# A change to a kernel

A Trainium2 kernel in Tile. Each change is traced through the code before it is run; then its result is given, and at the end why.

## The inputs

From the reference program:

~~~python
D_MODEL = 2048
BATCH = 1
SEQ = 512
DEPTH = 1
CHUNK = 64
PLE_DIM = 256
EPS = 1e-6
ATT_HEAD_DIM = 64
ATT_WIDTH = D_MODEL // 2
ATT_HEADS = ATT_WIDTH // ATT_HEAD_DIM
BAND_CHUNKS = 9
MAX_REL_DIST = 256
GLA_HEADS = 4
GLA_WIDTH = D_MODEL // 2
GLA_DV = GLA_WIDTH // GLA_HEADS
GLA_KEY_WIDTH = GLA_WIDTH // 2
GLA_DK = GLA_KEY_WIDTH // GLA_HEADS
GLA_GATE_RANK = 16
GLA_GATE_TAU = 16.0
MIX_WIDTH = ATT_WIDTH + GLA_WIDTH
IN_SPLITS = (ATT_WIDTH, ATT_WIDTH, ATT_WIDTH,
             GLA_KEY_WIDTH, GLA_KEY_WIDTH,
             GLA_WIDTH, GLA_WIDTH,
             GLA_GATE_RANK)
IN_PROJ_WIDTH = sum(IN_SPLITS)
D_FF = 5632
CONV_WIDTH = 3
kernel_name = "hybrid_chunked_attn_gla_convffn_ple"
_drawn_inputs = setup_inputs
def setup_inputs(seed: int = 0) -> dict:
    key = jax.random.key(seed)
    ks = jax.random.split(key, 20)
    f32 = jnp.float32
    def nrm(k, shape, scale):
        return jax.random.normal(k, shape, f32) * scale
    def gain(k, shape):
        return 1.0 + 0.05 * jax.random.normal(k, shape, f32)
    return {
        "x": nrm(ks[0], (BATCH, SEQ, D_MODEL), 1.0),
        "p": nrm(ks[1], (DEPTH, BATCH, SEQ, PLE_DIM), 1.0),
        "norm_mix_w": gain(ks[2], (DEPTH, D_MODEL)),
        "w_in": nrm(ks[3], (DEPTH, D_MODEL, IN_PROJ_WIDTH), D_MODEL ** -0.5),
        "att_rel_bias": nrm(ks[4], (DEPTH, ATT_HEADS, 2 * MAX_REL_DIST + 1), 0.3),
        "w_gla_gate_up": nrm(ks[5], (DEPTH, GLA_GATE_RANK, GLA_KEY_WIDTH), GLA_GATE_RANK ** -0.5),
        "b_gla_gate": nrm(ks[6], (DEPTH, GLA_KEY_WIDTH), 0.5),
        "gla_norm_w": gain(ks[7], (DEPTH, GLA_DV)),
        "w_out": nrm(ks[8], (DEPTH, MIX_WIDTH, D_MODEL), MIX_WIDTH ** -0.5),
        "norm_ffn_w": gain(ks[9], (DEPTH, D_MODEL)),
        "w_ffn_up": nrm(ks[10], (DEPTH, D_MODEL, 2 * D_FF), D_MODEL ** -0.5),
        "w_ffn_conv": nrm(ks[11], (DEPTH, CONV_WIDTH, 2 * D_FF), CONV_WIDTH ** -0.5),
        "b_ffn_conv": nrm(ks[12], (DEPTH, 2 * D_FF), 0.02),
        "w_ffn_down": nrm(ks[13], (DEPTH, D_FF, D_MODEL), D_FF ** -0.5),
        "norm_ple_w": gain(ks[14], (DEPTH, D_MODEL)),
        "w_ple_gate": nrm(ks[15], (DEPTH, D_MODEL, D_MODEL), D_MODEL ** -0.5),
        "w_ple_proj": nrm(ks[16], (DEPTH, PLE_DIM, D_MODEL), PLE_DIM ** -0.5),
        "final_norm_w": gain(ks[17], (D_MODEL,)),
    }
def setup_inputs(seed=0):
    import zlib
    import numpy as np
    out = dict(_drawn_inputs(seed))
    spreads = {}
    factors = {'gla_norm_w': 2.707, 'b_ffn_conv': 4.21, 'norm_ple_w': 21.289, 'att_rel_bias': 3.219}
    for name, (base, spread) in spreads.items():
        noise = np.random.default_rng([zlib.crc32(name.encode()), seed]).standard_normal(out[name].shape)
        drawn = base * np.exp(spread * noise) if base else spread * noise
        out[name] = __import__('jax').numpy.asarray(drawn.astype(out[name].dtype))
    for name, factor in factors.items():
        out[name] = (out[name] * factor).astype(out[name].dtype)
    return out
~~~

## The kernel

This version passes the check below. Parts that the changes do not touch are left out, as marked.

~~~python
from contextlib import ExitStack
import concourse.bass as bass
import concourse.tile as tile
from concourse import mybir
from concourse.masks import make_identity
from concourse._compat import with_exitstack
F32 = mybir.dt.float32
F32R = mybir.dt.float32r
I32 = mybir.dt.int32
AF = mybir.ActivationFunctionType
ALU = mybir.AluOpType
P = 128
T = 512
D = 2048
KD = D // P
CHUNK = 64
NCH = T // CHUNK
TT = T // P
EPS = 1e-6
DFF = 5632
FB = DFF // P
CHUNKS = (16, 14, 14)
TAU = 16.0
NEG = -1.0e30
OPS = ("R11", "R21", "R22", "N1", "T3", "N2", "T4")
PRODUCTS = {"P1": ("L11", "R11", "A"), "P2": ("L12", "R21", "B"), "P6": ("S2", "N2", "A"), "P5": ("S1", "N1", "C"),
            "P7": ("S3", "T3", "A"), "P3": ("S4", "R22", "C"), "P4": ("L22", "T4", "A"),
            "PP": ("L11", None, None)}
PLAIN = ("P1", "P2", "P6", "P5", "P7", "P3", "P4")
HALVES = ("P1", "P2", "P6", "P7", "P4", "P5", "P3")
RINGS = {"wr": ("r0", "r1", "r2"), "w": ("w0", "w1", "w2")}
# ... lines 32 to 38 stand in the diff
def encoder_block(ctx: ExitStack, tc: tile.TileContext, A, out):
    nc = tc.nc
    PSUM = bass.MemoryType.PSUM
    cp = ctx.enter_context(tc.tile_pool(name="const", bufs=1))
    tp = ctx.enter_context(tc.tile_pool(name="tmp", bufs=1))
    pg = ctx.enter_context(tc.tile_pool(name="pages", bufs=1))
    dp = ctx.enter_context(tc.tile_pool(name="dram", bufs=1, space=bass.MemoryType.DRAM))
    pctx = ExitStack()
    pm = pctx.enter_context(tc.tile_pool(name="pm", bufs=4, space=PSUM))
    pa = pctx.enter_context(tc.tile_pool(name="pa", bufs=4, space=PSUM))
    class InOrder:
        def __init__(self, engine):
            self.engine, self.on = engine, False
        def __getattr__(self, name):
            f = getattr(self.engine, name)
            def call(*args, **kw):
                ins = f(*args, **kw)
                if self.on:
                    tc.keep_in_program_order(ins)
                return ins
            return call
    vec, act, ten = InOrder(nc.vector), InOrder(nc.scalar), InOrder(nc.tensor)
    ident = cp.tile([P, P], F32, name="ident")
    make_identity(nc, ident)
    ones = cp.tile([P, P], F32, name="ones")
    nc.gpsimd.memset(ones, 1.0)
    columns = cp.tile([P, 4 * KD + 8], F32, name="cols")
    cols, epst, warm = columns[:, :4 * KD + 6], columns[:, 4 * KD + 6:4 * KD + 7], columns[:, 4 * KD + 7:]
# ... lines 67 to 83 left out
    def page(ring, name, dt=F32, shape=(P, 1024)):
        tags = rings[ring]
        i = counts.get(ring, 0)
        counts[ring] = i + 1
        tag = tags[i % len(tags)]
        return page_pool(tag).tile(list(shape), dt, tag=tag, name=name)
    late = []
    def page_pool(tag):
        return late[0] if tag in LATE else pg
# ... lines 93 to 97 left out
    def wtile(src, name, parts=1, between=None):
        n = src.shape[1]
        raw = page("wr", name + "_r")
        both = page("w", name + "_s", F32R, SPLIT)
        hi, lo = both[:, 48:1072], both[:, 1072:2096]
        w = n // parts
        for i in range(parts):
# ... lines 105 to 107 left out
            nc.sync.dma_start(raw[:, c], src[:, c])
# ... lines 109 to 111 left out
    def split(dst, src):
        nc.scalar.activation(dst[:, 0, :], src, AF.Copy)
        nc.vector.tensor_tensor(dst[:, 1, :], src, dst[:, 0, :].bitcast(F32), ALU.subtract)
    def split_scaled(dst, src, col):
        nc.scalar.activation(dst[:, 0, :], src, AF.Copy, scale=col)
        nc.vector.scalar_tensor_tensor(dst[:, 1, :], src, col, dst[:, 0, :].bitcast(F32), ALU.mult, ALU.subtract)
    def sq_acc(src, first, cl=slice(0, T)):
        if first:
            act.activation(acc[:, cl], src, AF.Square)
        else:
            s = tp.tile([P, T], F32, tag="sq", name="sq")[:, cl]
            act.activation(s, src, AF.Square)
            vec.tensor_tensor(acc[:, cl], acc[:, cl], s, ALU.add)
    def rstd_tok(parts, n, dst):
        nt = parts[0].shape[1] // P
        ms = psum_aux("ms")
        for t in range(nt):
            for i, sumsq in enumerate(parts):
# ... lines 130 to 171 left out
    def place(kt, half):
        t = first[kt // 4] if half and kt < 8 else front.x["R11" if kt < 8 else "R22" if half else "R21", kt % 8 // 4]
# ... lines 174 to 182 left out
    def vproj(src, c, evict, begins=False, between=None):
        ps = [psum_mm(f"v{c}_{t}") for t in range(TT)]
        for kp in range(KD // 2):
            xs = []
            if begins and kp > 0:
                xs.append(load_input(2 * kp))
            hi, lo = wtile(src[c, kp], f"wv{c}_{kp}", 2 if begins and kp < 2 else 1,
                           (lambda: xs.append(load_input(0))) if begins and kp == 0 else None)
            if begins:
                xs.append(load_input(2 * kp + 1))
                sq_acc(xs[0], kp == 0)
                sq_acc(xs[1], False)
                if kp == KD // 2 - 1:
                    first_stats()
            if between is not None:
                between(kp)
            for j in range(2):
                kt = 2 * kp + j
                wh = hi[:, j * T:(j + 1) * T]
                wl = lo[:, j * T:(j + 1) * T]
                for t in range(TT):
                    x = place(kt, t // 2)
                    sl = slice(t % 2 * P, t % 2 * P + P)
                    nc.tensor.matmul(ps[t], x[:, 0, sl], wh, start=kt == 0, stop=False)
                    nc.tensor.matmul(ps[t], x[:, 0, sl], wl, start=False, stop=False)
                    nc.tensor.matmul(ps[t], x[:, 1, sl], wh, start=False, stop=kt == KD - 1)
        for t in range(TT):
            evict(t, ps[t])
    def first_stats():
        rstd_tok([acc], D, rtok)
        nc.scalar.activation(rb, rstd_bc(rtok), AF.Copy)
    xa, xb = [], []
    def scratch(name, shape):
        return dp.tile(list(shape), F32, name=name)
# ... lines 217 to 232 stand in the diff
        vec.tensor_tensor(ops["T3"], b1, a1, ALU.subtract)
        store("T3")
        vec.scalar_tensor_tensor(ops["N2"], ops["N1"], -1.0, b1, ALU.mult, ALU.subtract)
        store("N2")
        vec.scalar_tensor_tensor(ops["T4"], ops["N2"], -1.0, b0, ALU.mult, ALU.subtract)
        store("T4")
        return ops
    X_TAGS = [(op, g) for op in ("R11", "R21", "N2", "N1", "T3", "R22", "T4") for g in range(2)]
    def xtile(op, g, name, dt=F32R):
        pool = xa[0] if X_TAGS.index((op, g)) < 6 else xb[0]
        return pool.tile([P, 2, 1024], dt, tag=f"{op}{g}", name=name)
    mixd = operand_scratch("mix", 8)
    ppd = scratch("ppd", (8, 2, P, T))
    nbank = [0]
    aux_tags = ["b4", "b5", "b6", "b7"]
    def aux_bank(name):
        nbank[0] += 1
        return pp_.tile([P, T], F32, tag=aux_tags[nbank[0] % len(aux_tags)], name=name)
    class Stage:
        def __init__(self, name, units, kb, xd, weights, after, sums, edge, last=PLAIN, begin=None, begin_at=0,
                     chained=False, pace=None, late=(), single=False, groups=None, head=None):
            head = head or edge
            self.name, self.kb, self.xd, self.weights, self.after = name, kb, xd, weights, after
            self.begin, self.begin_at, self.pace, self.late = begin, begin_at, pace, late
            self.chained, self.tail, self.quarter = chained, [None, None], None
            self.n = (4, kb - 4 - 2 * chained)
            self.x = {}
            n = len(units)
            self.units = [Unit(self, u, last if i >= n - 2 else PLAIN, head if i < 2 else edge if i >= n - 2 else sums)
                          for i, u in enumerate(units)]
            for i in range(n):
                self.units[i].pos = i
            if single:
                self.groups = [[self.units[i] for i in g] for g in groups or [(i,) for i in range(n)]]
                return
            self.units[0].first = True
            for i in range(2):
                self.units[i].head = i
                self.units[n - 2 + i].last = i
            self.groups = [self.units[:2]] + [[u] for u in self.units[2:-2]] + [self.units[-2:]]
        def load(self, op, g):
# ... lines 274 to 276 left out
            nc.sync.dma_start(t[:, 1, :w].bitcast(F32), self.xd[op, g][:, :w])
        def split(self, op, g, body=True, tails=(0, 1)):
# ... lines 279 to 284 left out
            if self.chained and g == 1:
                for i in tails:
                    c, src = slice(512 + 256 * i, 768 + 256 * i), self.tail[i][op]
                    act.activation(t[:, 0, c], src, AF.Copy)
                    vec.tensor_tensor(t[:, 1, c], src, t[:, 0, c].bitcast(F32), ALU.subtract)
# ... lines 290 to 292 left out
    class Unit:
        def __init__(self, stage, u, order, sums):
            self.stage, self.u, self.order, self.sums = stage, u, order, sums
            self.first, self.head, self.last = False, None, None
# ... lines 297 to 314 left out
    def memory_sums(unit):
        n = unit.stage.kb * P
        w = lambda q: unit.stage.weights(unit.u, q)
        for q in ("S1", "S2", "S3", "S4"):
            in_memory[unit, q] = dp.tile([P, n], F32, name=f"{unit.stage.name}{unit.u}{q}")
        S = lambda q: in_memory[unit, q]
        def first(q, src):
            tc.keep_in_program_order(nc.sync.dma_start(S(q), src, max_dma_last_dim=n))
        def added(q, src):
            tc.keep_in_program_order(nc.gpsimd.dma_start(S(q), src, accum_op=ALU.add, max_dma_last_dim=n))
        return [lambda: first("S1", w("L21")), lambda: added("S1", w("L22")), lambda: first("S3", w("L21")),
                lambda: first("S2", S("S1")), lambda: added("S2", w("L11")), lambda: added("S3", w("L11")),
                lambda: first("S4", S("S2")), lambda: added("S4", w("L12"))]
    def retire(tag):
        if tag in free:
            free.remove(tag)
        else:
            retired.append(tag)
    def release(tag):
        if tag in retired:
            retired.remove(tag)
        else:
            free.append(tag)
            issue()
    def raw_page(unit, name):
        unit.tag[name] = free.pop(0)
        t = page_pool(unit.tag[name]).tile([P, 1024], F32, tag=unit.tag[name], name=name.lower())
        unit.w[name] = t
# ... lines 343 to 346 left out
    def issue():
        kept, i = 0, 0
        while i < len(wanted):
# ... lines 350 to 359 left out
            src = lambda q: unit.stage.weights(unit.u, q)
            if name[0] == "L" or unit.sums == "mem":
                src = src if name[0] == "L" else lambda q: in_memory[unit, q]
                d = nc.sync.dma_start(t, src(name))
                if unit.stage is stages[-1] and unit.last is not None:
                    tc.keep_in_program_order(d)
            else:
                nc.sync.dma_start(t, src("L21"))
                nc.gpsimd.dma_start(t, src("L22" if name == "S1" else "L11"), accum_op=ALU.add)
# ... lines 369 to 405 left out
    def prep_high(i, own=None):
        if i >= len(steps):
            return None
        unit, prod = steps[i]
# ... lines 410 to 426 left out
        else:
            both = page("w", "wsplit", F32R, SPLIT)
            at = SHIFT.get(unit.kind, 3)
            hi, lo = both[:, at:at + 1024], both[:, at + 1024:at + 2048]
        act.activation(hi[:, :n], raw[:, :n], AF.Copy)
        unit.w[prod] = hi, lo
# ... lines 433 to 438 left out
    banks = [f"b{i}" for i in range(3)]
# ... lines 440 to 442 left out
    def product(unit, prod, between={}):
# ... lines 444 to 472 left out
    def value_collect(unit, prod):
# ... lines 474 to 478 left out
        if unit.lead.left[b] == 0:
            banks.append(tag)
        quarter, sign = QUARTERS[prod]
        s, h = int(quarter[1]) - 1, int(quarter[2]) - 1
        if h not in unit.pages:
            unit.pages[h] = page("x" if h else "u", "vo").rearrange("p (j f) -> p j f", j=2)
        for j in range(2):
            dst, src = unit.pages[h][:, j, s * 256:s * 256 + 256], t[:, j * 256:j * 256 + 256]
            r = (rtok if sign > 0 else gla["minus"])[:, 2 * h + j:2 * h + j + 1]
            if quarter not in unit.have:
                act.activation(dst, src, AF.Copy, scale=r)
            else:
                vec.scalar_tensor_tensor(dst, src, r, dst, ALU.mult, ALU.add)
# ... lines 492 to 494 left out
    def collect(unit, prod):
# ... lines 496 to 503 left out
        if unit.left[b] == 0:
            banks.append(tag)
        if unit.o is None:
            unit.o = page("u", "u").rearrange("p (s t) -> p s t", s=2)
# ... lines 508 to 521 left out
    gd = [operand_scratch(f"g{i}", n // 2) for i, n in enumerate(CHUNKS)]
    x3d = scratch("x3d", (8, P, 2, T))
    def load_x(src, unit):
        unit.xs = page("c", "xs").rearrange("p (s t) -> p s t", s=2)
        nc.sync.dma_start(unit.xs, src[unit.u])
# ... lines 527 to 529 left out
    def squares(unit, at, c=slice(0, T)):
        def square(s):
            if unit.first and s == 0:
                act.activation(acc[:, c], unit.xs[:, s, c], AF.Square)
            else:
                sqt[unit, s] = tp.tile([P, T], F32, tag="sq", name="sq")[:, c]
                act.activation(sqt[unit, s], unit.xs[:, s, c], AF.Square)
        def add(s):
            if (unit, s) in sqt:
                vec.tensor_tensor(acc[:, c], acc[:, c], sqt[unit, s], ALU.add)
        return [(at + i, k, lambda f=f, s=s: f(s)) for i, k, f, s in ((0, 2, square, 0), (1, 1, add, 0), (1, 2, square, 1),
                                                                      (2, 1, add, 1))]
    sqt = {}
    def weighted(col, unit):
        m = unit.u
        for s in range(2):
            act.activation(unit.o[:, s, :], unit.xs[:, s, :], AF.Copy, scale=col[:, m + 8 * s:m + 8 * s + 1])
    def last_quarter(nxt, col):
        def quarter(unit, name):
            m, s, h = unit.u, int(name[1]) - 1, int(name[2]) - 1
            c = slice(256 * h, 256 * h + 256)
            a0, a1, b0, b1 = (unit.o[:, i // 2, 256 * (i % 2):256 * (i % 2) + 256] for i in range(4))
            if name == "C11":
                t = page("x", "tp").rearrange("p (o t) -> p o t", o=4)
                nxt().tail[unit.last] = dict(R11=a0, R21=b0, R22=b1, N1=t[:, 0, :], T3=t[:, 1, :], N2=t[:, 2, :], T4=t[:, 3, :])
            t = nxt().tail[unit.last]
            def add():
                vec.tensor_tensor(unit.xs[:, s, c], unit.o[:, s, c], unit.xs[:, s, c], ALU.add)
            def scale():
                act.activation(unit.o[:, s, c], unit.xs[:, s, c], AF.Copy, scale=col[:, m + 8 * s:m + 8 * s + 1])
            def parts():
                if name == "C12":
                    vec.tensor_tensor(t["N1"], a0, a1, ALU.subtract)
                    vec.scalar_tensor_tensor(t["N2"], t["N1"], -1.0, b1, ALU.mult, ALU.subtract)
                    vec.tensor_tensor(t["T3"], b1, a1, ALU.subtract)
                if name == "C21":
                    vec.scalar_tensor_tensor(t["T4"], t["N2"], -1.0, b0, ALU.mult, ALU.subtract)
            agenda[now[0] + 1] += [(1, add), (2, scale)]
            agenda[now[0] + 2].append((1, parts))
        return quarter
    def after_norm(dst, xd, col):
        def after(unit):
# ... lines 572 to 578 stand in the diff
    rb2 = rb[:, None, :].broadcast_to([P, 2, T])
    held = {}
    def after_up(unit):
        f = unit.u
        def scale():
            vec.tensor_tensor(unit.o, unit.o, rb2, ALU.mult)
            unit.c = page("c", "cv").rearrange("p (s t) -> p s t", s=2)
        def tap(s, j):
            blk = s * FB + f
            u, c = unit.o[:, s, :], unit.c[:, s, :]
            if j == 2:
                act.activation(c, u, AF.Identity, scale=cw[:, blk, 2:3], bias=cw[:, blk, 3:4])
            else:
                d = 2 - j
                vec.scalar_tensor_tensor(c[:, d:], u[:, :T - d], cw[:, blk, j:j + 1], c[:, d:], ALU.mult, ALU.add)
        def gate():
            g = unit.c[:, 1, :]
            vec.tensor_tensor(g, unit.c[:, 0, :], g, ALU.mult)
        def join():
            ci, k, second = unit.slot
            if second:
                store_pair(gd[ci], k, held[0], unit.c[:, 1, :])
            else:
                held[0] = unit.c[:, 1, :]
        if unit.pos - len(unit.stage.units) in unit.stage.late:
            return [(0, 1, scale), (1, 1, lambda: [tap(0, 2), tap(1, 2)]), (2, 1, lambda: [tap(0, 1), tap(0, 0)]),
                    (3, 1, lambda: act.activation(unit.c[:, 0, :], unit.c[:, 0, :], AF.Gelu_apprx_tanh)),
                    (3, 3, lambda: [tap(1, 1), tap(1, 0)]), (4, 1, gate), (5, 1, join)]
# ... lines 607 to 609 left out
    def load_gate(unit):
        load_x(streams[3], unit)
        unit.pp = page("x", "ppl").rearrange("p (s t) -> p s t", s=2)
        nc.sync.dma_start(unit.pp, ppd[unit.u].rearrange("s p t -> p s t"))
    def after_gate(unit):
        o, xs = unit.o, unit.xs
        return [(0, 1, lambda: vec.tensor_tensor(o, o, rb2, ALU.mult)),
# ... lines 617 to 620 left out
                (4, 0, lambda: nc.sync.dma_start(x3d[unit.u], o))] + squares(unit, 2)
    blk2 = lambda w: lambda m, q: w[m + 8 * (q[1] == "2"), int(q[2]) - 1]
    stages = [Stage("wo", list(range(8)), 8, mixd, blk2(A["w_out"]), after_norm(streams[1], h2d, nffn), "s3", "dma",
                    begin=lambda u: load_x(streams[0], u), begin_at=6, chained=True)]
    order, f0, slots = [], 0, {}
    for ci, n in enumerate(CHUNKS):
        for k in range(n // 2):
            for second in range(2):
                f = f0 + k + second * n // 2
                order.append(f)
                slots[f] = (ci, k, second)
        f0 += n
    stages.append(Stage("up", order, 8, h2d, lambda f, q: A["w_up"][f + FB * (q[1] == "2"), int(q[2]) - 1], after_up,
                        "own", "own", chained=True, pace=(22, 5.8), late={-3: 2, -2: 6, -1: 12}, head="mem"))
    stages[0].quarter = last_quarter(lambda: stages[4], nffn)
    for u in stages[1].units:
        u.slot = slots[u.u]
# ... lines 638 to 644 left out
    def embedding(unit):
        hi, lo = unit.w["PP"]
        for i in range(4):
            if i % 2 == 0:
                tag = PP_PAGES[2 * unit.u + i // 2]
                o = page_pool(tag).tile([P, 1024], F32, tag=tag, name="pp_o").rearrange("p (s t) -> p s t", s=2)
# ... lines 651 to 661 left out
    def attend(unit):
        b, M = unit.u, {}
# ... lines 664 to 666 left out
        def load_e():
            if not bias:
                bias.append(pg.tile([P, 2, T], F32, tag="r7", name="bias"))
# ... lines 670 to 693 left out
        def scores(h):
            for s in range(2):
                psc = M["psc", s, h] = psum_aux("psc")
                for i, qt in enumerate(TILES[h]):
# ... lines 698 to 702 left out
        def soft(h):
            t, at = tile_("sc", 1024, bufs=2), 0
            for s in range(2):
                for i, qt in enumerate(TILES[h]):
                    n = P * (qt + 1)
                    sc = M["sc", s, qt] = t[:, at:at + n]
                    mx = M["mx", s, qt] = tile_("mx", 4, bufs=8)
                    at += n
# ... lines 711 to 720 left out
        def turn(h):
            for s in range(2):
                ptr = M["ptr", s] = psum_aux("ptr")
                for i, qt in enumerate(TILES[h]):
                    for kt in range(qt + 1):
                        ten.transpose(ptr[:, (2 * i + kt) * P:(2 * i + kt + 1) * P], M["sc", s, qt][:, kt * P:(kt + 1) * P], ident)
        def evict(h):
            n = 3 * P if h else T
            M["PT"] = tile_("PT", 2 * T).rearrange("p (s t) -> p s t", s=2)
            for s in range(2):
                act.activation(M["PT"][:, s, :n], M["ptr", s][:, :n], AF.Copy)
        def values(h):
            if h == 0:
                M["y"] = pp_.tile([P, T], F32, tag="b3", name="py")
            for i, qt in enumerate(TILES[h]):
                for kt in range(qt + 1):
                    for s in range(2):
                        o = (2 * i + kt) * P
                        ten.matmul(M["y"][s * 64:(s + 1) * 64, qt * P:(qt + 1) * P], M["V"][:, kt, s * 64:(s + 1) * 64],
                                   M["PT"][:, s, o:o + P], start=kt == 0, stop=kt == qt)
        def result():
            if b % 2 == 0:
                ypair[:] = [page("c", "yp").rearrange("p (s t) -> p s t", s=2)]
            act.activation(ypair[0][:, b % 2, :], M["y"], AF.Copy)
        items = [(1, 1, lambda: vec.tensor_tensor(o, o, rb2, ALU.mult)), (2, 0, load_e), (2, 2, high), (3, 1, low), (4, 1, mask), (5, 0, load_v), (11, 1, result)]
        if b % 2:
            items.append((12, 1, lambda: store_pair(mixd, b // 2, ypair[0][:, 0, :], ypair[0][:, 1, :])) if b < 7 else
                         (12, 6, lambda: tails.__setitem__(0, store_pair(None, 0, ypair[0][:, 0, :], ypair[0][:, 1, :]))))
        for h in range(3):
            items += [(t + h, k, lambda f=f, h=h: f(h)) for t, k, f in (
                (5, 6, scores), (6, 1, soft), (7, 1, normal), (7, 5, turn), (8, 1, evict), (8, 4, values))]
        return items
# ... lines 753 to 766 stand in the diff
                (1 if g < 2 else 0, 1.5, lambda: act.activation(unit.o, unit.o, AF.Silu))] + (
                    [(4, 1, times), (5, 1, pair)] if g < 2 else [(1, 1, times), (1, 3, pair)] if g == 2 else
                    [(0, 3, times), (0, 4, pair)])
    gla = {}
    def gt(name, tag, cols=T):
        return gla["pool"].tile([P, cols], F32, tag=tag, name=name)
    def gla_constants():
        gla["minus"] = gt("minus", "minus", TT)
        vec.tensor_scalar(gla["minus"], rtok, -1.0, None, ALU.mult)
        gla["reset"] = reset = gt("reset", "reset")
        nc.gpsimd.memset(reset, 1.0)
        nc.gpsimd.memset(reset.rearrange("p (c j) -> p c j", j=CHUNK)[:, :, 0:1], 0.0)
        gla["causal"] = causal = gla["pool"].tile([P, P], I32, name="causal")
        nc.gpsimd.memset(causal, 1)
        nc.gpsimd.affine_select(causal, causal, pattern=[[1, P]], compare_op=ALU.is_ge, fill=0, base=0, channel_multiplier=-1)
        gla["at"] = gt("attnT", "attnT")
        nc.gpsimd.memset(gla["at"], 0.0)
        gla["up"] = gt("up2", "up2")[0:32]
        nc.sync.dma_start(gla["up"], A["gate_up"])
    by_chunk = lambda x: x.rearrange("p (c j) -> p c j", j=CHUNK)
    def gla_head(unit):
        hd, M = unit.u - 16, {}
        b = bgate[:, hd:hd + 1]
        def load_v():
            M["V"] = gt("vg", "vg", 1024).rearrange("p (t v) -> p t v", t=TT)
            nc.sync.dma_start(M["V"], vgd[hd])
        def logits():
            M["pz"] = psum_aux("pz")
            ten.matmul(M["pz"], gla["up"][:, hd * P:(hd + 1) * P], gla["lr"], start=True, stop=True)
# ... lines 796 to 825 left out
        def gates_begin():
            i = base[unit]
            for t, k, f in ((0, 0, load_v), (0, 6, logits), (1, 2, softplus), (1, 3, least), (2, 2, logs), (3, 1, sums),
                            (4, 1, powers), (4, 3, falls), (6, 1, decays)):
                agenda[i + t].append((k, f))
# ... lines 831 to 858 left out
        def masked():
            vec.copy_predicated(gla["at"].rearrange("p (t j) -> p t j", j=P),
# ... lines 861 to 872 left out
        def outputs(vb):
            po = M["po", vb] = psum_aux("po")
            for t in range(TT):
                sl = slice(t * P, (t + 1) * P)
                ten.matmul(po[:, sl], M["V"][:, t, vb * P:vb * P + P], gla["at"][:, sl], start=True, stop=t == 0)
                if t > 0:
                    ten.matmul(po[:, sl], M["S"][t][:, vb * P:(vb + 1) * P], M["eb"][:, sl], start=False, stop=True)
        def evict(vb):
            if vb == 0:
                M["o"] = (page("x", "og") if hd == 3 else pg.tile([P, 1024], F32, tag="r7", name="og")).rearrange("p (v t) -> p v t", v=2)
# ... lines 883 to 905 left out
        unit.early = gates_begin
# ... lines 907 to 923 left out
        if u >= 20:
            return A["w_v_a"][(u - 20) // 2, int(s), k, u % 2]
        if u >= 16:
            return A["w_blk"][16 + u - 16 + 4 * s, k]
        j = {"1": u, "2": 8 + u}[q[1]] if u < 8 else 24 + 2 * (u - 8) + (q[1] == "2")
        return A["w_blk"][j, int(q[2]) - 1]
    linear = Stage("in", [16, 20, 21, 17, 22, 23, 18, 8, 9, 19], 8, None, front_weights, front_after, "own", "own", single=True,
                   groups=((0,), (1, 2), (3,), (4, 5), (6,), (7,), (8,), (9,)))
    front = Stage("in", [0, 1, 2, 3, 4, 5, 6, 7, 10, 11], 8, None, front_weights, front_after, "dma", "dma", single=True)
    linear.x = front.x
    for u in linear.units:
        if u.u >= 20:
            u.kind, u.half, u.c = "v", u.u % 2, (u.u - 20) // 2
            u.pages = {}
            if u.half:
                u.lead = linear.units[u.pos - 1]
                u.banks = u.lead.banks
    embed = Stage("pp", [0, 1, 2, 3], 8, None, lambda u, q: A["w_ple_proj"][u], lambda u: [], "dma", "dma", single=True)
    for u in embed.units:
        u.order, u.uses, u.made, u.kind = ("PP",), dict(L11=1), set(), "pp"
    mids = streams[1:3] + [scratch("x2d_", (8, P, 2, T)), streams[3]]
    for ci, n in enumerate(CHUNKS):
        stages.append(Stage(f"dn{ci}", list(range(8)), n // 2, gd[ci], blk2(A[f"w_dn{ci}"]),
                            after_add(mids[ci + 1]) if ci < 2 else after_norm(streams[3], h3d, nple),
                            "dve", "own", begin=lambda u, s=mids[ci]: load_x(s, u), begin_at=0 if ci else 8, late={}, head="own" if ci == 1 else "mem"))
    stages.append(Stage("pg", list(range(8)), 8, h3d, blk2(A["w_ple_gate"]), after_gate, "own", "own", last=HALVES,
                        begin=load_gate, begin_at=9, chained=True, pace=(15, 5.3), late={}, head="mem"))
    stages[4].quarter = last_quarter(lambda: stages[8], nple)
# ... lines 952 to 958 stand in the diff
    for st in stages:
        for group in st.groups:
            base[group[0]] = base[group[-1]] = len(steps)
            steps += [(u, p) for p in group[0].order for u in group]
            for u in group:
# ... lines 964 to 970 stand in the diff
        i0 = base[a.units[-1]]
        for n, p in enumerate(PLAIN):
            op = PRODUCTS[p][1]
            for g in range(2):
                start = 2 * n + 2 + g
                if g and b.chained:
                    start = max(start, 5)
                at = 2 * n + (11 if g else 8)
                if g and b.chained and op in ("R21", "T4"):
                    at = max(at, 14 if op == "R21" else 15)
                agenda[i0 + start].append((0, lambda b=b, op=op, g=g: b.load(op, g)))
                agenda[i0 + at].append((3, lambda b=b, op=op, g=g: b.split(op, g)))
    for st in (linear, front):
        for u in st.units:
            if 16 <= u.u < 20:
                items = gla_head(u)
# ... lines 987 to 993 stand in the diff
        for g in range(2):
            kept = (op, g) == ("T3", 1)
            agenda[i0 + (13 if kept else n + 1 + g)].append((0, lambda op=op, g=g: wo.load(op, g)))
# ... lines 997 to 1003 stand in the diff
        return raw
    def embedding_split(raw, t):
        ps_[:] = [t.rearrange("p h (k t) -> p k h t", k=2)]
        act.activation(t[:, 0, :], raw, AF.Copy)
        vec.tensor_tensor(t[:, 1, :], raw, t[:, 0, :].bitcast(F32), ALU.subtract)
    raws = {}
    agenda[i0 + 2].append((0, lambda: raws.update(p=embedding_load(pg.tile([P, 1024], F32, tag="r7", name="pT")))))
    agenda[i0 + 5].append((1, lambda: embedding_split(raws["p"], xtile("T3", 1, "ps"))))
    def attention_done():
        actx.close()
        late.append(ctx.enter_context(tc.tile_pool(name="late", bufs=1, side="right", reuse_waits="tile")))
        use_rings(BACK_RINGS)
        banks.append("b3")
        free.extend(("r6", "r7", "r8"))
        issue()
        nc.sync.dma_start(cw, A["conv"])
# ... lines 1020 to 1028 stand in the diff
    for st in stages:
        for group in st.groups:
            for n, u in enumerate(group):
                if st.begin:
                    wait = st.begin_at + 9 * n * (st.name == "dn0") if u.head is not None else 2 * n * (u.last is not None)
                    if st.pace and len(group) == 1:
                        wait = int(st.pace[0] + st.pace[1] * u.pos) - 5 - base[u] + base[st.units[0]]
                    if st.name == "dn0" and u.pos == 2:
                        wait = 5
                    agenda[base[u] + n + wait].append((0, lambda u=u: u.stage.begin(u)))
    EARLY = {-10: (-3, "R21", 1), -7: (-2, "N2", 0), -6: (-1, "N2", 1)}
    x3 = {}
    half = P * D * 2
    out_lo = out[:half // 2].rearrange("(m p s t) -> m p s t", m=4, p=P, s=2)
    out_turned = {0: out[half // 2:half].rearrange("(j t q f) -> j q t f", j=2, t=P, q=2),
                  256: out[half:].rearrange("(j t q f) -> j q t f", j=2, t=P, q=4)}
    lo_half, hi_half = slice(0, 256), slice(256, T)
    def reload(i):
        t = xtile(("R11", "R21")[i // 2], i % 2, "x3", F32)
        for j in range(2):
            m = 2 * i + j
            if m < 6:
                x3[m] = t[:, j, :].rearrange("p (s t) -> p s t", s=2)
                tc.keep_in_program_order(nc.sync.dma_start(x3[m], x3d[m]))
    sq_page = {}
    both = slice(0, 2)
    def spare(name):
        tag = free.pop(0)
        return page_pool(tag).tile([P, 1024], F32, tag=tag, name=name)
# ... lines 1058 to 1067 left out
        if unit not in sq_page:
# ... lines 1069 to 1071 left out
    for n in range(3):
        agenda[end + 7 + n].append((0, lambda n=n: reload(n)))
# ... lines 1074 to 1110 left out
    xa.append(ctx.enter_context(tc.tile_pool(name="xa", bufs=1, side="right")))
    xb.append(ctx.enter_context(tc.tile_pool(name="xb", bufs=1)))
    for op, g in X_TAGS:
        front.x[op, g] = xtile(op, g, f"in_{op}{g}")
    def operand_sums(k):
# ... lines 1116 to 1118 left out
        a0, a1, b0, b1 = (pair[:, i // 2, 256 * (i % 2):256 * (i % 2) + 256] for i in range(4))
# ... lines 1120 to 1123 left out
        v.scalar_tensor_tensor(b0, b1, -1.0, b0, ALU.mult, ALU.subtract)
        for op, src in (("N2", b1), ("N1", a0), ("T3", a1), ("T4", b0)):
            split(front.x[op, k // 4][:, :, k % 4 * 256:k % 4 * 256 + 256], src)
# ... lines 1127 to 1131 left out
    with tc.tile_pool(name="first", bufs=1, side="right") as fp:
# ... lines 1133 to 1142 left out
        gl = page("wr", "wgate_r")
        nc.sync.dma_start(gl[:, :256], A["w_gate"])
        glh = page("w", "glh", F32R, SPLIT)
# ... lines 1146 to 1162 left out
    free.extend(("c0", "r0", "r1", "r2"))
# ... lines 1164 to 1167 left out
    pp_ = ctx.enter_context(tc.tile_pool(name="banks", bufs=1, space=PSUM, reuse_waits="tile"))
# ... lines 1169 to 1171 left out
    def open_attention():
        gctx.close()
        att.append(actx.enter_context(tc.tile_pool(name="att", bufs=1, side="right", reuse_waits="tile")))
    agenda[base[front.units[0]] + 9].append((1.5, open_attention))
    agenda[base[linear.units[-1]]].append((0, lambda: retire("c0")))
    use_rings(FRONT_RINGS)
    counts["u"] = 1
    for e in (vec, act, ten):
        e.on = True
    for i, (unit, prod) in enumerate(steps[:-4]):
        st = unit.stage
        now[0] = i
        todo = sorted(agenda[i], key=lambda x: x[0])
# ... lines 1185 to 1196 left out
        if st.chained and st is not wo:
            norm_step(i - base[st.units[0]])
# ... lines 1199 to 1202 left out
        if i == len(steps) - 5:
            add_gated(units[-2], both, lo_half)
        collect(unit, prod)
        if i == len(steps) - 5:
            make_square(units[-2], both, lo_half)
        if st.chained and st is not wo and unit.head is not None and i == base[unit] + 11:
            norm_root()
        if st is stages[-1] and unit.last is not None:
            if prod == "P4":
                times_norm(unit, both, lo_half)
        elif prod == unit.order[-1]:
            begin = i + 1
            if st.pace:
                begin = max(begin, base[st.units[0]] + int(st.pace[0] + st.pace[1] * unit.pos))
            if unit.pos - len(st.units) in st.late:
                begin += st.late[unit.pos - len(st.units)]
            for at, k, f in st.after(unit):
                agenda[begin + at].append((k, f))
    def sum_tokens(ms, parts):
        for t in range(2):
            for n, q in enumerate(parts):
# ... lines 1224 to 1243 left out
    u6, u7 = units[-2:]
# ... lines 1245 to 1284 left out
    finish(0)
    product(u7, "P3")
    for u in (u6, u7):
        weigh_part(u, (1,), hi)
    add_gated(u6, 0, hi)
    make_square(u6, 0, hi)
    finish(1)
    collect(u7, "P3")
    turned = {}
    def turn(c, q, j, tag):
        t = turned[c, q, j] = pp_.tile([P, T], F32, tag=tag, name="turned")
        for i in range(4):
            x = x3[q % 2 * 4 + i][:, q // 2, c + j * P:c + j * P + P]
            ten.transpose(t[:, i * P:(i + 1) * P], x, ident)
    outs = []
    def leave(c, q, j, engine):
        if len(outs) % 2 == 0:
            outs.append(spare("turned").rearrange("p (j f) -> p j f", j=2))
            o = outs[-1][:, 0]
        else:
            o = outs[-1][:, 1]
            outs.append(None)
        r = by_token[c][:, j:j + 1]
        if engine is vec:
            vec.tensor_scalar(o, turned[c, q, j], r, None, ALU.mult)
        else:
            act.activation(o, turned[c, q, j], AF.Copy, scale=r)
        nc.sync.dma_start(out_turned[c][j, q if c else q // 2], o)
# ... lines 1313 to 1320 stand in the diff
    square = sq_page[u7][:, 0, hi]
    vec.tensor_tensor(square, u7.xs[:, 0, hi], u7.xs[:, 0, hi], ALU.mult)
    weigh_part(u6, (0,), hi)
    ms1, ms2 = psum_aux("ms"), psum_aux("ms")
    sum_tokens(ms1, [acc[:, hi], sq(u6, 1, hi), sq(u7, 1, hi), sq(u6, 0, hi)])
    turn(256, 0, 0, tags[4])
    sum_tokens(ms2, [square])
    turn(256, 0, 1, tags[5])
    turn(256, 2, 0, tags[0])
    finish(3)
    by_token[256] = token_root(ms1, "root1", ms2)
# ... lines 1332 to 1338 stand in the diff
    for c, q, j, engine in ((256, 0, 0, act), (256, 0, 1, vec), (256, 2, 0, vec), (0, 3, 1, vec), (256, 2, 1, act)):
        leave(c, q, j, engine)
    turn(256, 1, 1, tags[3])
    for c, q, j, engine in ((256, 3, 0, vec), (256, 3, 1, act), (256, 1, 0, vec), (256, 1, 1, act)):
        leave(c, q, j, engine)
def _blocks(w):
    import numpy as np
    k, m = w.shape
    return np.ascontiguousarray(w.reshape(k // 1024, 8, P, m // P, P).transpose(3, 0, 2, 1, 4).reshape(m // P, k // 1024, P, 1024))
def _vblocks(w):
    import numpy as np
    return np.ascontiguousarray(w.reshape(KD // 2, 2, P, 2, T).transpose(3, 0, 2, 1, 4).reshape(2, KD // 2, P, 1024))
def _layout(x, p, norm_mix_w, w_in, att_rel_bias, w_gla_gate_up, b_gla_gate, gla_norm_w,
            w_out, norm_ffn_w, w_ffn_up, w_ffn_conv, b_ffn_conv, w_ffn_down,
            norm_ple_w, w_ple_gate, w_ple_proj, final_norm_w):
    import numpy as np
    c = np.ascontiguousarray
    cols = lambda v: c(v.reshape(-1, P).T)
    wi = w_in[0]
    a = {
        "x": c(x[0].T).reshape(KD, P, T),
        "p": c(p[0, 0].T).reshape(2, P, T),
        "cols": c(np.concatenate([cols(v) for v in (norm_mix_w[0], norm_ffn_w[0], norm_ple_w[0], final_norm_w,
                                                    b_gla_gate[0], gla_norm_w[0])], axis=1)),
        "gate_up": np.concatenate([w_gla_gate_up[0], w_gla_gate_up[0]], axis=0),
        "w_blk": _blocks(np.concatenate([wi[:, 0:2048], wi[:, 3072:4096], wi[:, 5120:6144]], axis=1)),
        "w_v_a": c(wi[:, 2048:3072].reshape(2, 2, 4, P, 2, 2, 256).transpose(4, 5, 0, 1, 3, 2, 6).reshape(2, 2, 2, 2, P, 1024)),
        "w_v_g": _vblocks(wi[:, 4096:5120]),
# ... lines 1367 to 1374 left out
    for ci, n in enumerate(CHUNKS):
# ... lines 1376 to 1381 left out
def kernel(**inputs):
# ... lines 1383 to 1387 left out
    A = {}
    for n, a in arrays.items():
        A[n] = nc.dram_tensor("in_" + n, a.shape, mybir.dt.from_np(a.dtype), kind="ExternalInput").ap()
# ... lines 1391 to 1400 left out
~~~

## The check

Each version is built for the chip and then run in the instruction-level simulator with its race detector on. The run must end, and the outputs must be finite and agree with the reference within bounds. A version can fail by a data race, a semaphore race, a deadlock, NaN or inf, wrong values, a read of memory that it has not written, or a refusal by the build. The simulator fills memory that was never written with NaN and refuses most reads of bytes that still belong to an earlier tile. Tile gives a tile its slot at its first write; tiles of one tag take their slots in the order in which the code first writes them, while other ready work may be reordered; a deadlock over slots is found when the kernel is built.

## Change 1, to the kernel above

~~~diff
--- before.py
+++ after.py
@@ -32,7 +32,7 @@
 SHIFT = {"v": 32, "pp": 48}
 SPLIT = (P, 2096)
 FRONT_RINGS = {"u": ("u0", "u1"), "c": ("c0",), "x": ("r6",)}
-BACK_RINGS = {"u": ("u2", "u3", "u0", "u1"), "c": ("c1", "c2", "c0"), "x": ("x0", "x1")}
+BACK_RINGS = {"u": ("u1", "c1", "u0", "u3"), "c": ("c2", "c0", "u2"), "x": ("x0", "x1")}
 PAIR_TAGS = ("r3", "r4", "r5", "r6", "r7", "u0", "u1", "c0")
 LATE = ("c1", "x0", "x1", "u2", "u3", "c2", "r8")
 @with_exitstack
@@ -217,16 +217,16 @@
     def operand_scratch(name, kb):
         n = (min(4, kb), kb - 4)
         return {(op, g): dp.tile([P, n[g] * 256], F32, name=f"{name}_{op}{g}") for op in OPS for g in range(2)}
-    def store_operand(xd, op, k, src):
+    def store_operand(xd, op, k, src, queue=None):
         c = k % 4 * 256
-        nc.sync.dma_start(xd[op, k // 4][:, c:c + 256], src)
-    def store_pair(xd, k, a, b, t=None):
+        (queue or nc.sync).dma_start(xd[op, k // 4][:, c:c + 256], src)
+    def store_pair(xd, k, a, b, t=None, queue=None):
         t = (page("x", "tp") if t is None else t).rearrange("p (o t) -> p o t", o=4)
         a0, a1, b0, b1 = a[:, 0:256], a[:, 256:512], b[:, 0:256], b[:, 256:512]
         ops = dict(R11=a0, R21=b0, R22=b1, N1=t[:, 0, :], T3=t[:, 1, :], N2=t[:, 2, :], T4=t[:, 3, :])
         def store(*names):
             for op in names if xd else ():
-                store_operand(xd, op, k, ops[op])
+                store_operand(xd, op, k, ops[op], queue if op[0] == "R" else None)
         store("R11", "R21", "R22")
         vec.tensor_tensor(ops["N1"], a0, a1, ALU.subtract)
         store("N1")
@@ -572,7 +572,7 @@
             if unit.last is not None:
                 return [(1, 0, lambda: nc.sync.dma_start(dst[unit.u], unit.xs))] + squares(unit, 6 + unit.last * 2)
             return [(0, 1, lambda: residual(dst, unit)), (1, 2, lambda: weighted(col, unit)),
-                    (2, 1, lambda: store_pair(xd, unit.u, unit.o[:, 0, :], unit.o[:, 1, :]))] + squares(unit, 3)
+                    (2, 1, lambda: store_pair(xd, unit.u, unit.o[:, 0, :], unit.o[:, 1, :]))] + squares(unit, 3 + (unit.head == 1))
         return after
     def after_add(dst):
         return lambda unit: [({0: 2, 1: 8}.get(unit.head, 0), 1, lambda: residual(dst, unit))]
@@ -753,14 +753,15 @@
     tails = [None, None]
     def load_heads(unit):
         g = unit.u - 8
-        unit.M = {"on": page("x" if g < 3 else "c", "on").rearrange("p (s t) -> p s t", s=2)}
+        t = page("x", "on") if g < 3 else page_pool("c1").tile([P, 1024], F32, tag="c1", name="on")
+        unit.M = {"on": t.rearrange("p (s t) -> p s t", s=2)}
         nc.sync.dma_start(unit.M["on"], ond[g])
     def after_gates(unit):
         g, M = unit.u - 8, unit.M
         def times():
             vec.tensor_tensor(unit.o, unit.o, M["on"], ALU.mult)
         def pair():
-            ops = store_pair(mixd if g < 3 else None, 3 + g, unit.o[:, 0, :], unit.o[:, 1, :])
+            ops = store_pair(mixd if g < 3 else None, 3 + g, unit.o[:, 0, :], unit.o[:, 1, :], queue=act if g < 2 else None)
             if g == 3:
                 tails[1] = ops
         return [(0, 1, lambda: vec.tensor_tensor(unit.o, unit.o, rb2, ALU.mult)),
@@ -952,7 +953,7 @@
     stages[0].tail = tails
     stages[:0] = [linear, front, embed]
     wo = stages[3]
-    PP_PAGES = ("u2", "u3", "c2", "u1", "c1", "c2", "u1", "c1")
+    PP_PAGES = ("u2", "u3", "c2", "u1", "c1", "u2", "u3", "c2")
     units = [u for st in stages for u in st.units]
     steps = []
     base = {}
@@ -964,7 +965,9 @@
                 u.paired = len(group) > 1
             need = [[(u, name) for name in (NEEDS[u.sums] if u.kind != "pp" else ("L11",))] for u in group]
             wanted += [e for es in zip(*need) for e in es]
-    MEMORY = ((lambda: 12, 6, (4,)), (lambda: base[stages[4].units[4]], 5, (5, 7, 8)))
+    MEMORY = [[(4, 0), lambda: 1, 3], [(4, 1), lambda: base[front.units[0]] + 4, 5]]
+    for n, (h, k) in enumerate(((5, 0), (5, 1), (7, 0), (7, 1), (8, 0), (8, 1))):
+        MEMORY.append([(h, k), lambda n=n: base[stages[4].units[4]] + 40 * n, 5])
     agenda = [[] for _ in range(len(steps) + 60)]
     now = [0]
     for a, b in zip(stages[3:], stages[4:]):
@@ -987,7 +990,7 @@
                 u.follow = lambda unit, items=items: items
                 u.early()
             elif 8 <= u.u < 12:
-                agenda[base[u] + (3, 6, 3, 6)[u.u - 8]].append((0, lambda u=u: load_heads(u)))
+                agenda[base[u] + (5, 6, 3, 6)[u.u - 8]].append((0, lambda u=u: load_heads(u)))
     i0 = base[front.units[-1]]
     for n, p in enumerate(PLAIN):
         op = PRODUCTS[p][1]
@@ -997,7 +1000,7 @@
             agenda[i0 + (15 if kept else n + 5)].append((3, lambda op=op, g=g: wo.split(op, g, True, ())))
         at = (7, 7, 8, 9, 15, 10, 11)[n]
         agenda[i0 + at].append((3.5, lambda op=op: wo.split(op, 1, False, (0,))))
-        at, k = ((8, 1), (9, 1), (10, 1), (12, 1), (15, 3.6), (14, 3), (15, 3.6))[n]
+        at, k = ((9, 1), (10, 1), (11, 1), (12, 1), (15, 3.6), (14, 3), (15, 3.6))[n]
         agenda[i0 + at].append((k, lambda op=op: wo.split(op, 1, False, (1,))))
     def embedding_load(raw):
         nc.sync.dma_start(raw.rearrange("p (k t) -> p k t", k=2), A["p"].rearrange("k p t -> p k t"))
@@ -1020,9 +1023,8 @@
     def more_banks():
         aux_tags[:] = ["b6", "b7"]
         banks.extend(("b4", "b5"))
-    for b0, gap, heads in MEMORY:
-        ops = [[op for u in stages[h].units[:2] for op in memory_sums(u)] for h in heads]
-        for n, op in enumerate(sum(ops, [])):
+    for (h, k), b0, gap in MEMORY:
+        for n, op in enumerate(memory_sums(stages[h].units[k])):
             agenda[b0() + n * gap].append((0, op))
     agenda[base[front.units[7]] + 7 + 12].append((5, attention_done))
     agenda[i0 + 11].append((0, more_banks))
@@ -1313,8 +1315,9 @@
     tags = [banks.pop(0) for _ in range(6)]
     for n, (q, j) in enumerate(((1, 0), (1, 1), (3, 0), (3, 1))):
         turn(0, q, j, tags[n])
+    leave(0, 1, 0, act)
     times_norm(u7, 0, hi)
-    leave(0, 1, 0, act)
+    leave(0, 1, 1, act)
     table("sqrt_and_others")
     finish(2)
     add_gated(u7, 0, hi)
@@ -1332,7 +1335,6 @@
     weigh_part(u7, (0,), hi)
     turn(256, 2, 1, aux_tags[(nbank[0] + 1) % 2])
     turn(256, 3, 0, aux_tags[nbank[0] % 2])
-    leave(0, 1, 1, act)
     leave(0, 3, 0, act)
     turn(256, 3, 1, tags[1])
     turn(256, 1, 0, tags[2])
~~~

### Trace

1. Diff, in order.
 - `BACK_RINGS`: page tags u0 to u3 and c0 to c2 are dealt anew to rings u and c.
 - `store_operand`, `store_pair`: new `queue` argument, used only for the ops R11, R21, R22.
 - `after_norm`: `squares` one step later for the unit with `head == 1` (tag `sq`, `acc`).
 - `load_heads`: g=3 takes tag c1 directly.
 - `pair`: `queue=act` for g<2.
 - `PP_PAGES`: the last three entries change.
 - `MEMORY`: one entry per unit (DRAM sums S1 to S4).
 - `load_heads` for u=8 moves from +3 to +5.
 - Tail splits of R11, R21, N2 move one step later.
 - The `memory_sums` loop is rewritten.
 - Ending: `leave(0, 1, 0, act)` and `leave(0, 1, 1, act)` move earlier.

2. Could the ring change put two live tiles in one slot, or make a slot cycle? `linear` and `front` have ten units each, one u page per unit but one per pair of value units, starting from `counts["u"] = 1` over ("u0","u1"). The twentieth unit (u=11) has index 18, so u0; u=10 has u1. With seven steps per front unit, u=11 starts at base[front.units[7]]+14 and takes its page there, before `attention_done` at +19. The body of `use_rings` is left out. If it resets counts, `wo` units 0 to 3 get u1, c1, u0, u3 for `o` and c2, c0, u2, c2 for `xs`. If not, the u sequence starts at index 19, u3.
 - u0 holds `tails[1]` (`unit.o` of u=11), last split at i0+15, with i0=base[front.units[-1]]. `wo` starts at i0+7+4=i0+11, and its third unit first collects at i0+25. Without a reset, index 22 is the fourth `wo` unit, whose first collect is at i0+32, after the last tail split in code order. Slots are taken at first write, so that collect would not have to wait for splits queued behind it on in-order engines. Step 3 weighs the two readings.

3. Which reading of `use_rings` fits the passing code? Without a reset the old ring at index 19 gives u1, and u0 only at index 22, again the fourth `wo` unit, collecting at i0+32. That would not have blocked the passing version in this way, so its run does not settle it; the resetting reading is likely the right one. Under it the old c ring gave `on`=c1, then c2, c0; the new code names c1 for `on` and starts the ring at c2. The new layout is then the old one renamed: u2→u1, u3→c1, u1→u3 in ring u and c1→u2 in ring c. Ring lengths and reuse distances stay 4 and 3. c0 holds `tails[0]` until i0+15; the second `wo` unit loads `xs` there at i0+11+1+6=i0+18. This closes.

4. Do PP pages meet the new owners? By index: u2, u3, c2, u1, c1, u2, u3, c2, two per embed unit, steps i0+7 to i0+10. u1 (index 3) follows u=10's `o`, whose last code use is the `pair` around base[front.units[7]]+15. c1 (index 4) follows `on` of g=3, read by `times` at i0+7. Afterwards u1 goes to `wo` unit 0 at i0+11, c1 to unit 1 at i0+12, and c2 to `xs` at i0+17. Every first write comes later in code than the previous tile's last use, so the slot wait points backwards.

5. Does `page_pool("c1")` exist when called? c1 is in `LATE`, so `late[0]` is needed. u=11 loads at base+6, which is +20 against `attention_done` at +19. One step to spare; closed.

6. Is `act.dma_start` legal and ordered? `queue or nc.sync`: `InOrder` defines neither `__bool__` nor `__len__` on the class, so it is true. Its wrapper forwards to `nc.scalar.dma_start`; the Trainium skill's DMA page makes plain copies from ACT an HWDGE form. Sources are slices of `unit.o`, written by `times` one step earlier (4 then 5), so for this data ACT waits only on earlier vector work. `mixd` is a Tile DRAM tile, so later `wo.load` reads on sync are tracked. Other callers pass no queue; "N" and "T" ops stay on sync.

7. Does the later load for u=8 still precede its use? `after_gates` reads `unit.M` at the end of step base+6; the load is at base+5. FRONT x is r6 alone: on8 at b8+5, tp8 at b8+12, on9 at b8+13, so the order of first writes is unchanged for these.

8. Squares: with interleaved products head 0 begins at B and head 1 at B+1. Head 0 writes `acc` at B+3, squares s=1 into `sq` at B+4 and adds at B+5 (key 1). Head 1 now squares at B+5 (key 2), adds at B+6, squares again at B+6 and adds at B+7. The single `sq` slot is always released by an add earlier in code, and `acc` is started first. Head None or 0 adds zero. The next unit begins about B+8. This is sound.

9. Tail splits: tails[1] is set at i0+7 (key 4). R11 splits at i0+9 and feeds P1 at i0+11; R21 at i0+10 feeds i0+13; N2 at i0+11 feeds i0+15. Each producer still comes before its matmul in code.

10. `MEMORY`: with the three stages prepended, index 4 is `up`, 5 `dn0`, 7 `dn2`, 8 `pg`. Each unit yields eight ops. (4,0): 1, 4, …, 22. (4,1): 70+4=74, …, 109, while `up` begins at 70+70+4+56=200. For the others the old 48 ops at gap 5 equal 40·n+5·m, the same steps: 228 to 463, before `dn0` at 200+308=508. `n=n` binds. S2 still copies S1 after its add, and the list order is kept. Weight lookahead in `issue` is left out, but tens of steps separate last write and use.

11. Ending: `leave(0, 1, 0)` and `leave(0, 1, 1)` remain the first two leaves, sharing one page's halves. tags[1] holds turned[0,1,1] and is rewritten by `turn(256, 3, 1, tags[1])`, still later. `by_token[0]` must exist before `times_norm(u7, 0, hi)`; its creation is left out, and `leave(0, 1, 0)` crosses only that hi-column call. Copy stands in every activation table set, so the `table` call does not matter.

12. Forecast: no fault follows from the printed lines. The riskiest new access is the `wo` outputs in u1 and c1 just after the PP pages; it is closed by `PP_PAGES` using them last at indices 3 and 4, before the first `wo` collect. Remaining doubt lies in left-out lines that might name ring tags.

Verdict before the run: it passes the check (chance of passing: 85 in 100).

### Result

The version passed the check. It also gave the right result on a Trainium2 chip.

## Why change 1 passed

A near version deadlocked:

~~~text
DeadlockException: Deadlock detected!
Tile xs_7678 (needed by I-7679, InstDMACopy from kernel.py::526) is waiting for a slot of tag 'c0' of pool 'pages' (bufs=1); all of that tag's slots are held by yp_6725.
Tile pp_o_7314 (needed by I-7322, InstActivation from kernel.py::55) is waiting for a slot of tag 'x1' of pool 'late' (bufs=1); all of that tag's slots are held by tp_7283.
Tile pp_7362 (needed by I-7363, InstMatmult from kernel.py::55) is waiting for a slot of tag 'b7' of pool 'banks' (bufs=1); all of that tag's slots are held by pp_7315.
[cut]
~~~

From that version to this one:

~~~diff
--- before.py
+++ after.py
@@ -33,5 +33,5 @@
 SPLIT = (P, 2096)
 FRONT_RINGS = {"u": ("u0", "u1"), "c": ("c0",), "x": ("r6",)}
-BACK_RINGS = {"u": ("u2", "u3", "u0", "u1"), "c": ("c1", "c2", "c0"), "x": ("x0", "x1")}
+BACK_RINGS = {"u": ("u1", "c1", "u0", "u3"), "c": ("c2", "c0", "u2"), "x": ("x0", "x1")}
 PAIR_TAGS = ("r3", "r4", "r5", "r6", "r7", "u0", "u1", "c0")
 LATE = ("c1", "x0", "x1", "u2", "u3", "c2", "r8")
@@ -754,5 +754,6 @@
     def load_heads(unit):
         g = unit.u - 8
-        unit.M = {"on": page("x" if g < 3 else "c", "on").rearrange("p (s t) -> p s t", s=2)}
+        t = page("x", "on") if g < 3 else page_pool("c1").tile([P, 1024], F32, tag="c1", name="on")
+        unit.M = {"on": t.rearrange("p (s t) -> p s t", s=2)}
         nc.sync.dma_start(unit.M["on"], ond[g])
     def after_gates(unit):
@@ -953,5 +954,5 @@
     stages[:0] = [linear, front, embed]
     wo = stages[3]
-    PP_PAGES = ("u2", "u3", "c2", "x1", "u1", "c1", "c2", "x1")
+    PP_PAGES = ("u2", "u3", "c2", "u1", "c1", "u2", "u3", "c2")
     units = [u for st in stages for u in st.units]
     steps = []
~~~

The easiest place to break is the embedding output, whose pages are filled while the last operands of `wo` are still live. In the printed agenda the `wo` tail splits, on an engine held in program order, run until i0+15, with i0 = `base[front.units[-1]]`. The `pair` of u=11 writes its `tp` page at i0+7; `T3` and `T4` from that page are split only at i0+15. The embed steps are i0+7 to i0+10.

The near version put `x1` at indices 3 and 7 of `PP_PAGES`. Its message shows `pp_o_7314`, needed by an activation, waiting for `x1` held by `tp_7283`, which is likely u=11's tile. Likely index 3 applies, at i0+8. That activation then stands on ACT ahead of the splits that would free the page. The wait on `b7` follows, since `pp_7315` is not evicted. The `c0` wait likely follows too: `yp_6725` is still to be read by its `R22` split, queued behind at i0+10.

This version's `PP_PAGES = ("u2", "u3", "c2", "u1", "c1", "u2", "u3", "c2")` has no `x1`. Its u1 was last read at i0+1 and c1 at i0+7, before their writes at i0+8 and i0+9. The rule for these pages, one slot per tag (`bufs=1`), granted at first write, comes from the message, the code and the notes of the check.

The trace in hindsight. Step 4 decided it: it matched u1 and c1 to their previous owners' last uses, though for u2, u3 and c2 at indices 5 to 7 it only asserted the order, and it never looked at `x0` and `x1`.

Step 2 is false in "last split at i0+15" for u0: that page supplies only R11, R21 and R22, and R22 splits at i0+14. Step 3 is false in "c0 holds `tails[0]` until i0+15": `yp` supplies the same three, and R22 of that tail splits at i0+10. Neither changes the verdict.

Step 3's resetting reading of `use_rings` rested on left-out lines; the pass agrees with it but does not print it. Steps 10 and 11 also left the lookahead in `issue` and the creation of `by_token[0]` open; the pass settles both for this schedule.

To carry over. When single-slot pages are reassigned by hand, compare each new first write with the last reader of the tag's previous tile. If that reader stands later on the same engine kept in program order, the build will find a deadlock.
